# A change to a kernel

A Trainium2 kernel in Tile for eight cores. Each change is traced through the code before it is run; then its result is given, and at the end why.

## The inputs

From the reference program:

~~~python
D_MODEL = 1024
BATCH = 1
SEQ = 512
DEPTH = 2
CHUNK = 64
EPS = 1e-6
ROPE_THETA = 10000.0
A_WIDTH = 512
A_GROUPS = 4
A_GROUP_DIM = A_WIDTH // A_GROUPS
A_BLOCK = 128
B_HEADS = 4
B_HEAD_DIM = 128
B_WIDTH = B_HEADS * B_HEAD_DIM
IDX_HEADS = 8
IDX_DIM = 64
TOPK_MAX = 256
Q_BLOCK = 128
SPLIT_SIZES = (A_WIDTH, A_WIDTH, A_WIDTH,
               B_WIDTH, B_WIDTH, B_WIDTH, B_WIDTH,
               IDX_HEADS * IDX_DIM, IDX_DIM, IDX_HEADS,
               D_MODEL, D_MODEL)
IN_WIDTH = sum(SPLIT_SIZES)
kernel_name = "hybrid_gmlp_dsa_gated_trunk"
_drawn_inputs = setup_float32
def setup_float32(seed: int = 0) -> dict:
    key = jax.random.key(0)
    ks = jax.random.split(key, 16)
    f32 = jnp.float32
    nrm = lambda k, shape, scale: jax.random.normal(k, shape, f32) * scale
    return {
        "x": jax.random.normal(ks[0], (BATCH, SEQ, D_MODEL), f32),
        "norm_g": 1.0 + nrm(ks[1], (DEPTH, D_MODEL), 0.02),
        "w_in": nrm(ks[2], (DEPTH, D_MODEL, IN_WIDTH), D_MODEL ** -0.5),
        "gate_b": nrm(ks[3], (DEPTH, 2, D_MODEL), 0.02),
        "a_ln_g": 1.0 + nrm(ks[4], (DEPTH, A_WIDTH), 0.02),
        "a_ln_b": nrm(ks[5], (DEPTH, A_WIDTH), 0.02),
        "a_ws": nrm(ks[6], (DEPTH, A_GROUPS, A_BLOCK, A_BLOCK), A_BLOCK ** -0.5),
        "a_bs": 1.0 + nrm(ks[7], (DEPTH, A_GROUPS, A_BLOCK), 0.02),
        "q_norm_g": 1.0 + nrm(ks[8], (DEPTH, B_HEAD_DIM), 0.02),
        "k_norm_g": 1.0 + nrm(ks[9], (DEPTH, B_HEAD_DIM), 0.02),
        "w_oa": nrm(ks[10], (DEPTH, A_WIDTH, D_MODEL), A_WIDTH ** -0.5),
        "w_ob": nrm(ks[11], (DEPTH, B_WIDTH, D_MODEL), B_WIDTH ** -0.5),
        "w_out": nrm(ks[12], (DEPTH, D_MODEL, D_MODEL), D_MODEL ** -0.5),
    }
def setup_float32(seed=0):
    import zlib
    import numpy as np
    out = dict(_drawn_inputs(seed))
    spreads = {}
    factors = {'norm_g': 3.473,
     'gate_b': 8.0,
     'a_ln_g': 8.0,
     'a_ln_b': 8.0,
     'a_bs': 8.0,
     'q_norm_g': 8.0,
     'k_norm_g': 8.0}
    for name, (base, spread) in spreads.items():
        noise = np.random.default_rng([zlib.crc32(name.encode()), seed]).standard_normal(out[name].shape)
        drawn = base * np.exp(spread * noise) if base else spread * noise
        out[name] = __import__('jax').numpy.asarray(drawn.astype(out[name].dtype))
    for name, factor in factors.items():
        out[name] = (out[name] * factor).astype(out[name].dtype)
    return out
def setup_inputs():
    return {k: jnp.asarray(v).astype(jnp.bfloat16) for k, v in setup_float32(0).items()}
~~~

## The kernel

This version passes the check below.

~~~python
import numpy as np
import ml_dtypes
import concourse.bass as bass
from concourse import mybir
from concourse.kernels.custom_comms.operand import get_peer_info
from concourse.libnrt import ArmIdentity
AF = mybir.ActivationFunctionType
ALU = mybir.AluOpType
AX = mybir.AxisListType
BF = mybir.dt.bfloat16
F16 = mybir.dt.float16
F32 = mybir.dt.float32
I32 = mybir.dt.int32
EPS = 1e-6
NEG = -1.0e30
NEGT = -1.0e29
GONE = -3.0e38
GROUPS = [list(range(8))]
ROUNDS = 11
OUT = range(0, 8, 2)
C_U, C_V, C_Z, C_BQ, C_BK, C_BV, C_BZ, C_IQ, C_GA, C_GB = (
    0, 512, 1024, 1536, 2048, 2560, 3072, 3584, 4168, 5192)
def input_shard_spec():
    return {"x": (None, ("core_a", "core_b", "hbm"), None)}
def _tables():
    pos = np.arange(512, dtype=np.float32)
    def rope(dim):
        inv = (10000.0 ** (-np.arange(0, dim, 2, dtype=np.float32) / dim)).astype(np.float32)
        ang = pos[:, None] * inv[None, :]
        return np.cos(ang).astype(np.float32), np.sin(ang).astype(np.float32)
    ci, si = rope(64)
    cq, sq = rope(128)
    core = np.zeros((8, 128, 140), np.float32)
    p = np.arange(128)
    f = p % 32
    sgn = np.where((p % 64) < 32, -1.0, 1.0).astype(np.float32)
    for c in range(8):
        rows = slice(64 * c, 64 * c + 64)
        core[c, :, 0:64] = ci[rows, :][:, f].T
        core[c, :, 64:128] = si[rows, :][:, f].T * sgn[:, None]
        core[c, :, 128] = np.where((c % 2 == 0) & (p >= 64), 0.0, 1.0)
        core[c, c // 4, 130] = 1.0
        core[c, :, 131:139] = np.where(np.arange(8) > c, NEG, 0.0)
    rq = np.zeros((128, 2, 4, 64), np.float32)
    for n in range(4):
        rq[:, 0, n, :] = cq[128 * n:128 * n + 128]
        rq[:, 1, n, :] = sq[128 * n:128 * n + 128]
    return core, rq.reshape(128, 512).astype(np.float16)
class InOrder:
    def __init__(self, tc, eng):
        self.tc, self.eng, self.last = tc, eng, None
    def chain(self, ins):
        if self.last is not None:
            after(self.tc, ins, self.last, mybir.DependencyClass.NoSync)
        self.last = ins
    def __getattr__(self, name):
        fn = getattr(self.eng, name)
        def call(*args, **kw):
            i = fn(*args, **kw)
            self.chain(i.ins)
            return i
        return call
def after(tc, later, earlier, kind=mybir.DependencyClass.Sync):
    reason = mybir.DependencyReason.DATA if kind == mybir.DependencyClass.Sync else mybir.DependencyReason.SCHED_ONLY
    tc.add_manual_dep(later, earlier.name, mybir.DependencyInfo(kind, reason))
def kernel(tc, ins, outs):
    nc = tc.nc
    out = outs[0]
    core_np, rq_np = _tables()
    core_t = nc.inline_tensor(core_np, "t_core")
    rq_t = nc.inline_tensor(rq_np, "t_rq")
    pid = nc.sync.partition_id()
    pida = nc.scalar.partition_id()
    V, A, G, T, S = (InOrder(tc, e) for e in (nc.vector, nc.scalar, nc.gpsimd, nc.tensor, nc.sync))
    with tc.sbuf_pool(name="sb", bufs=1) as sb, tc.sbuf_pool(name="wk", bufs=1) as wk, tc.psum_pool(name="ps", bufs=8) as ps:
        def bank(shape, dt=F32, tag="t"):
            return ps.tile(shape, dt, name="bk_" + tag, tag=tag, bufs={"c": 3, "t": 2, "s": 1, "d": 1}[tag])
        def st(shape, dt, name):
            return sb.tile(shape, dt, name=name)
        def bc(ap, shape):
            return ap.to_broadcast(shape)
        G_ = [None]
        def load(t, src):
            i = S.dma_start(out=t, in_=src)
            if G_[0] is not None:
                after(tc, i.ins, G_[0])
        xn = st([64, 1024], BF, "xn")
        load(xn[:], ins["x"][0])
        vec = st([16, 128], BF, "vec")
        sel = st([128, 2, 2, 64], BF, "sel")
        perm = st([128, 2, 2, 32], BF, "perm")
        qkr = st([2, 2, 128], BF, "qkr")
        eyeb = st([128, 128], BF, "eyeb")
        eye16 = st([128, 128], F16, "eye16")
        onesb = st([128, 128], BF, "onesb")
        gbr = st([4, 128], BF, "gbr")
        core = st([128, 140], F32, "core")
        adm = st([128, 8], BF, "adm")
        rq = st([128, 2, 4, 64], F16, "rq")
        W = [{}, {}]
        def weights(l):
            d, w = W[l], ins["w_in"][l]
            rows = "(a p) n -> p a n"
            def tile(key, shape, name=None):
                if key not in d:
                    d[key] = wk.tile(shape, BF, name=name or key)
                return d[key]
            def cols(key, col, n, name=None, o=0, tot=None, ks=slice(0, 8)):
                t = tile(key, [128, 8, tot or n], name)
                load(t[:, ks, o:o + n], w[128 * ks.start:128 * ks.stop, col].rearrange(rows, p=128))
            if l:
                yield lambda: cols("idx", slice(C_IQ + 512, C_IQ + 584), 72, o=512, tot=584)
            n = 512 if l else 584
            for h in range(2):
                yield lambda h=h: cols("idx", slice(C_IQ, C_IQ + n), n, tot=584, ks=slice(4 * h, 4 * h + 4))
                if l == 0 and h == 0:
                    yield lambda: load(vec[0:16, :], ins["norm_g"][:, :].rearrange("l (k p) -> (l k) p", p=128))
            def small0():
                load(core[:], core_t[bass.ds(pid, 1)].rearrange("o p f -> p (o f)"))
                load(qkr[0:1, :, :], ins["q_norm_g"][:, :])
                load(qkr[1:2, :, :], ins["k_norm_g"][:, :])
                for l in range(2):
                    load(gbr[2 * l:2 * l + 2, :], ins["gate_b"][l].rearrange("a n -> (a n)")[bass.ds(pid * 256, 256)].rearrange("(j p) -> j p", p=128))
            if l == 0:
                yield small0
            cv = bass.ds(pid * 128 + (pid + 4) // 8 * (C_BV - C_V + 512) * -1 + C_BV, 128)
            def small():
                load(rq[:], rq_t[:, :].rearrange("p (a n d) -> p a n d", a=2, n=4))
            yield lambda: cols("vq", bass.ds(pid * 128 + C_BQ, 128), 128, o=128, tot=256)
            if l == 0:
                yield small
            def small2():
                t = tile("ws", [64, 4, 128])
                load(t[:], ins["a_ws"][l, :, bass.ds((pid % 2) * 64, 64), :].rearrange("g i j -> i g j"))
                t = tile("row", [1, 1280])
                load(t[:, 768:1280], ins["a_ln_g"][l:l + 1, :])
                load(t[:, 0:512], ins["a_ln_b"][l:l + 1, :])
                load(t[:, 512:768].rearrange("o (g i) -> o g i", g=4), ins["a_bs"][l:l + 1, :, bass.ds((pid % 2) * 64, 64)])
            yield lambda: cols("vq", cv, 128, tot=256)
            yield lambda: cols("uz", bass.ds(pid * 256 + (pid + 6) // 8 * 512 + pid // 4 * 1536, 256), 256)
            yield small2
            yield lambda: cols("g", bass.ds(pid * 256 + C_GA, 256), 256)
            def ow(key, a, b, n):
                t = tile(key, [128, n, 1024], f"{key}{l}")
                load(t[:, a:b, :], ins[key][l, 128 * a:128 * b, :].rearrange(rows, p=128))
            for h in range(2):
                yield lambda h=h: ow("w_oa", 2 * h, 2 * h + 2, 4)
            for h in range(2):
                yield lambda h=h: ow("w_out", h, h + 1, 8)
            for h in range(2):
                yield lambda h=h: ow("w_ob", 2 * h, 2 * h + 2, 4)
            for a, b in ((2, 4), (4, 5), (5, 6), (6, 8)):
                yield lambda a=a, b=b: ow("w_out", a, b, 8)
        todo = [*weights(0), *weights(1)]
        def pump(n, gate):
            G_[0] = gate.ins if isinstance(gate, bass.BassInstruction) else gate
            for _ in range(n):
                if todo:
                    todo.pop(0)()
        pump(6, None)
        V.memset(onesb[:], 1.0)
        G.affine_select(out=eyeb[:], in_=onesb[:], pattern=[[-1, 128]], compare_op=ALU.is_equal, fill=0.0, base=0, channel_multiplier=1)
        G.tensor_copy(out=eye16[:], in_=eyeb[:])
        ones2 = st([128, 256], BF, "ones2")
        V.memset(ones2[:], 1.0)
        G.affine_select(out=sel[:], in_=ones2[:].rearrange("p (a h j) -> p a h j", a=2, h=2), pattern=[[-64, 2], [0, 2], [-1, 64]], compare_op=ALU.is_equal, fill=0.0, base=0, channel_multiplier=1)
        G.affine_select(out=perm[:], in_=ones2[:, 0:128].rearrange("p (a h j) -> p a h j", a=2, h=2), pattern=[[-64, 2], [32, 2], [-1, 32]], compare_op=ALU.is_equal, fill=0.0, base=-32, channel_multiplier=1)
        selb = sel[:].rearrange("p a h j -> p (a h j)")
        permb = perm[:].rearrange("p a h j -> p (a h j)")
        eyeb, eye16, onesb = eyeb[:], eye16[:], onesb[:]
        ones32 = st([64, 128], F32, "ones32")
        V.memset(ones32[:], 1.0)
        ones16 = st([64, 128], BF, "ones16")
        V.memset(ones16[:], 1.0)
        mhalf = st([128, 4], F32, "mhalf")
        V.memset(mhalf[:], -0.5)
        warm = st([128, 512], BF, "warm")
        V.memset(warm[:], 1.0)
        def heat(dst, n, gate=None):
            for i in range(n):
                m = T.matmul(dst, lhsT=warm[:, 0:128], rhs=warm[:, 0:dst.shape[-1]], start=True, stop=True, skip_group_check=True)
                if gate is not None and i == 0:
                    after(tc, m.ins, gate.ins)
        hb = bank([128, 512], tag="s")
        heat(hb[:], 4)
        xT = st([128, 8, 64], F32, "xT")
        x1 = st([128, 8, 64], F32, "x1T")
        pv = bank([128, 16], BF)
        vecT = st([128, 16], F32, "vecT")
        gbh = st([128, 4], F32, "gbh")
        yA = [st([64, 8, 256], BF, f"yA{q}") for q in range(len(OUT))]
        for l in range(2):
            d = W[l]
            def wt(shape, dt, name):
                return wk.tile(shape, dt, name=name)
            kiT = wt([128, 8, 64], F16, "kiT")
            hA = [wt([128, 4, 8, 64], F16, f"hA{q}") for q in range(2)]
            kvA = wt([128, 8, 512], F16, "kvA")
            qvA = wt([128, 8, 128], F16, "qvA")
            g1 = wt([128, 8, 128], F16, "g1")
            g2 = wt([128, 8, 128], F16, "g2")
            shared = [kiT[:], hA[0][:], qvA[:], kvA[:], g1[:], g2[:], hA[1][:]] + ([y[:] for y in yA] if l else [])
            with tc.collective(replica_groups=GROUPS, shared_outs=shared, sems=len(shared)) as cc:
                def send(i, dst, src, pat):
                    n0 = len(nc.cur_bb.bb.instructions)
                    inc = cc.remote_dma_broadcast_einops(dst, src, remote_sem=cc.sems[i], **pat)
                    trig = [t for t in nc.cur_bb.bb.instructions[n0:] if "Trigger" in type(t).__name__][-1]
                    G.chain(trig)
                    cc.wait_inc(cc.sems[i], inc, acquire=[dst])
                    return trig
                GATHER = dict(repeat="R p f -> S p R f")
                hT = wt([128, 8, 64], F16, "hT")
                if l == 0:
                    hi = hT
                    ss = wt([64, 2], F32, "ss")
                    sqj = wt([64, 1024], BF, "sqj")
                    A.activation(out=sqj[:, 0:512], in_=xn[:, 0:512], func=AF.Square, accum_out=ss[:, 0:1])
                    V.scalar_tensor_tensor(out=sqj[:, 512:1024], in0=xn[:, 512:1024], scalar=1.0, in1=xn[:, 512:1024], op0=ALU.mult, op1=ALU.mult, accum_out=ss[:, 1:2])
                    ms = wt([64, 1], F32, "ms")
                    V.tensor_scalar(out=ms[:], in0=ss[:, 1:2], scalar1=1.0 / 1024, scalar2=EPS, op0=ALU.mult, op1=ALU.add)
                    V.scalar_tensor_tensor(out=ms[:], in0=ss[:, 0:1], scalar=1.0 / 1024, in1=ms[:], op0=ALU.mult, op1=ALU.add)
                    rstd = wt([64, 1], F32, "rstd")
                    G.tensor_tensor(out=rstd[:], in0=ms[:], in1=mhalf[0:64, 0:1], op=ALU.pow)
                    heat(hb[:], 6)
                    dg = [wt([64, 64], BF, f"dg{q}") for q in range(2)]
                    V.tensor_scalar(out=dg[0][:], in0=eyeb[0:64, 0:64], scalar1=rstd[:], scalar2=None, op0=ALU.mult)
                    V.scalar_tensor_tensor(out=dg[1][:], in0=eyeb[0:64, 0:64], scalar=rstd[:], in1=dg[0][:], op0=ALU.mult, op1=ALU.subtract)
                    ph = bank([128, 8, 64], tag="c")
                    for k in range(8):
                        for q in range(2):
                            T.matmul(ph[:, k, :], lhsT=xn[:, k * 128:k * 128 + 128], rhs=dg[q][:], start=(q == 0), stop=(q == 1))
                    T.transpose(pv[:, 0:16], vec[0:16, :], eyeb[0:16, 0:16])
                    A.copy(vecT[:, 0:16], pv[:, 0:16])
                    pb = bank([128, 8, 64], BF, tag="c")
                    for k in range(8):
                        T.transpose(pb[:, k, :], xn[:, k * 128:k * 128 + 128], eyeb[0:64, 0:64])
                    pr1 = bank([128, 64])
                    for q in range(2):
                        T.matmul(pr1[:], lhsT=ones16[:], rhs=dg[q][:], start=(q == 0), stop=(q == 1))
                    pgb = bank([128, 4], BF)
                    T.transpose(pgb[:], gbr[:], eyeb[0:4, 0:4])
                    r1b = wt([128, 64], F32, "r1b")
                    A.copy(xT[:], pb[:])
                    A.copy(r1b[:], pr1[:])
                    A.activation(out=gbh[:], in_=pgb[:], func=AF.Copy, scale=0.5)
                    for hf in range(2):
                        o = slice(4 * hf, 4 * hf + 4)
                        V.tensor_tensor(out=hT[:, o, :], in0=ph[:, o, :], in1=bc(vecT[:, o].unsqueeze(2), [128, 4, 64]), op=ALU.mult)
                    send(1, hA[0][:], hT[:, 0:4, :], dict(repeat="R p k i -> S p k R i"))
                    c12 = wt([64, 2], F32, "c12")
                    gr = wt([128, 8, 64], F32, "gr")
                else:
                    hi = wt([128, 8, 64], F16, "hi")
                    sq = wt([128, 8, 64], BF, "sq")
                    xg = wt([128, 8, 64], F32, "xg")
                    hb = bank([128, 512], tag="s")
                    for hf in range(2):
                        o = slice(4 * hf, 4 * hf + 4)
                        A.activation(out=sq[:, o, :], in_=xT[:, o, :], func=AF.Square)
                        V.tensor_tensor(out=hi[:, o, :], in0=xT[:, o, :], in1=gr[:, o, :], op=ALU.mult)
                        G.tensor_tensor(out=xg[:, o, :], in0=xT[:, o, :], in1=gr[:, o, :], op=ALU.mult)
                    heat(hb[:], 2)
                    pss = bank([64, 1])
                    for k in range(8):
                        T.matmul(pss[:], lhsT=sq[:, k, :], rhs=onesb[:, 0:1], start=(k == 0), stop=(k == 7))
                    ms = wt([64, 1], F32, "ms")
                    rstd = wt([64, 1], F32, "rstd")
                    dg = wt([64, 64], F32, "dg")
                    prs = bank([128, 64])
                wi = d["idx"]
                pk = bank([128, 72], tag="c")
                pi = [bank([128, 128], tag="c") for _ in range(2)]
                def proj(h, *bb):
                    for b in bb:
                        for k in range(4 * h, 4 * h + 4):
                            if b == 0:
                                for s in range(2):
                                    T.matmul(pk[64 * s:64 * s + 64, 0:64], lhsT=wi[:, k, 512:576], rhs=hi[:, k, :], start=(k == 0), stop=(k == 7), skip_group_check=True)
                            elif b < 5:
                                T.matmul(pi[b // 3][:, (b - 1) % 2 * 64:(b - 1) % 2 * 64 + 64], lhsT=wi[:, k, 128 * b - 128:128 * b], rhs=hi[:, k, :], start=(k == 0 and b % 2 == 1), stop=(k == 7), skip_group_check=True)
                            else:
                                for s in range(2):
                                    T.matmul(pk[64 * s:64 * s + 64, 64:72], lhsT=hi[:, k, :], rhs=wi[:, k, 576:584], start=False, stop=(k == 7), skip_group_check=True)
                xi = wt([128, 320], F16, "xi")
                t1 = wt([128, 5, 64], F32, "t1")
                t2 = wt([128, 5, 64], F32, "t2")
                qk16 = wt([128, 5, 64], F16, "qk16")
                pkr = bank([128, 64])
                proj(0, 0)
                proj(1, 0)
                qk2 = wt([2, 128], BF, "qk2")
                V.tensor_scalar(out=qk2[:], in0=qkr[:, l, :], scalar1=core[0:2, 130:131], scalar2=None, op0=ALU.mult)
                if l:
                    pump(1, V.tensor_scalar(out=ms[:], in0=pss[:], scalar1=c12[:, 0:1], scalar2=c12[:, 1:2], op0=ALU.mult, op1=ALU.add))
                    G.tensor_tensor(out=rstd[:], in0=ms[:], in1=mhalf[0:64, 0:1], op=ALU.pow)
                gs = wt([128, 128], F32, "gs")
                gt = wt([128, 128], F32, "gt")
                if l == 0:
                    V.tensor_copy(adm[:], core[:, 131:139])
                A.copy(xi[:, 256:320], pk[:, 0:64])
                V.tensor_tensor(out=t1[:, 4, :], in0=pk[:, 0:64], in1=core[:, 0:64], op=ALU.mult)
                if l == 0:
                    proj(0, 1)
                    proj(1, 1)
                T.matmul(pkr[:], lhsT=permb, rhs=xi[:, 256:320], start=True, stop=True)
                V.tensor_tensor(out=t2[:, 4, :], in0=pkr[:], in1=core[:, 64:128], op=ALU.mult)
                if l:
                    V.tensor_scalar(out=dg[:], in0=eyeb[0:64, 0:64], scalar1=rstd[:], scalar2=None, op0=ALU.mult)
                if l:
                    heat(hb[:], 3)
                    T.matmul(prs[:], lhsT=ones32[:], rhs=dg[:], start=True, stop=True)
                    V.tensor_tensor(out=t1[:, 4, :], in0=t1[:, 4, :], in1=t2[:, 4, :], op=ALU.add)
                    prb = wt([128, 64], F32, "prb")
                    iki = V.tensor_tensor(out=qk16[:, 4, :], in0=t1[:, 4, :], in1=prs[:], op=ALU.mult)
                    V.tensor_tensor(out=hT[:, 0:4, :], in0=xg[:, 0:4, :], in1=bc(prs[:].unsqueeze(1), [128, 4, 64]), op=ALU.mult)
                    A.copy(prb[:], prs[:])
                else:
                    iki = ild = V.tensor_tensor(out=qk16[:, 4, :], in0=t1[:, 4, :], in1=t2[:, 4, :], op=ALU.add)
                qs = [slice(0, 2), slice(2, 4)]
                def rope(q, t, src, o):
                    V.tensor_tensor(out=t[:, qs[q], :], in0=src[:, 0:128].rearrange("p (b i) -> p b i", b=2), in1=bc(core[:, o:o + 64].unsqueeze(1), [128, 2, 64]), op=ALU.mult)
                if l:
                    proj(0, 1)
                    proj(0, 2)
                    proj(1, 1)
                else:
                    proj(0, 2)
                proj(1, 2)
                A.copy(xi[:, 0:128], pi[0][:])
                rope(0, t1, pi[0], 0)
                for b in (3, 4):
                    proj(0, b)
                    proj(1, b)
                proj(0, 5)
                proj(1, 5)
                A.copy(xi[:, 128:256], pi[1][:, 0:128])
                iw = wt([128, 8], F32, "iw")
                A.copy(iw[:], pk[:, 64:72])
                rope(1, t1, pi[1], 0)
                send(0, kiT[:], qk16[:, 4, :], GATHER)
                if l:
                    send(1, hA[0][:], hT[:, 0:4, :], dict(repeat="R p k i -> S p k R i"))
                    ild = G.tensor_tensor(out=hT[:, 4:8, :], in0=xg[:, 4:8, :], in1=bc(prb[:].unsqueeze(1), [128, 4, 64]), op=ALU.mult)
                pump(6, ild)
                send(6, hA[1][:], hT[:, 4:8, :], dict(repeat="R p k i -> S p k R i"))
                for q in range(2):
                    pir = bank([128, 128], tag="c")
                    T.matmul(pir[:], lhsT=permb, rhs=xi[:, 128 * q:128 * q + 128], start=True, stop=True)
                    rope(q, t2, pir, 64)
                    V.tensor_tensor(out=qk16[:, qs[q], :], in0=t1[:, qs[q], :], in1=t2[:, qs[q], :], op=ALU.add)
                wd = wt([128, 8, 128], F16, "wd")
                for h in (0, 1, 4, 6):
                    A.activation(out=wd[:, h, :], in_=eye16, func=AF.Copy, scale=iw[:, h:h + 1])
                for e, hs in ((V, (2, 3)), (G, (5, 7))):
                    for h in hs:
                        e.tensor_scalar(out=wd[:, h, :], in0=eye16, scalar1=iw[:, h:h + 1], scalar2=None, op0=ALU.mult)
                pq = [bank([128, 2, 128], tag="t") for _ in range(2)]
                def vqproj(dst, o, rs, first, h):
                    for n in rs:
                        for k in range(4 * h, 4 * h + 4):
                            T.matmul(dst(n), lhsT=hA[h][:, k % 4, 2 * n:2 * n + 2, :].rearrange("p r i -> p (r i)"), rhs=d["vq"][:, k, o:o + 128], start=(k == 0 and n in first), stop=(k == 7), skip_group_check=True)
                order = [(0, 2), (1, 3), (4, 6), (5, 7)]
                rl = wt([128, 8, 256], F16, "rl")
                pS2 = bank([128, 512], tag="s")
                pS = pS2[:, 0:256]
                if l:
                    heat(pS2[:], 1)
                pgs = pS2[:, 256:384]
                T.matmul(pgs, lhsT=onesb[0:2, :], rhs=qk2[:], start=True, stop=True)
                T.matmul(pS[:], lhsT=eyeb, rhs=bc(adm[:].unsqueeze(2), [128, 8, 32]), start=True, stop=False)
                for bi, hs in enumerate(order):
                    psc = bank([128, 2, 256], tag="c" if bi < 3 else "d")
                    s = hs[0] % 2
                    for j, h in enumerate(hs):
                        for kh in range(2):
                            T.matmul(psc[64 * kh:64 * kh + 64, j, :], lhsT=qk16[64 * s:64 * s + 64, h // 2, :],
                                     rhs=kiT[64 * s:64 * s + 64, :, kh::2], start=True, stop=True)
                    if bi % 2 == 0:
                        irl = A.activation(out=rl[:, 2 * bi:2 * bi + 2, :], in_=psc[:], func=AF.Relu)
                    else:
                        irl = V.tensor_scalar(out=rl[:, 2 * bi:2 * bi + 2, :], in0=psc[:], scalar1=0.0, scalar2=None, op0=ALU.max)
                A.copy(gs[:], pgs)
                A.activation(out=gt[:, 0:64], in_=pgs[:, 64:128], func=AF.Copy, scale=-1.0)
                junk1 = wt([128, 1], F32, "junk1")
                A.activation(out=junk1[:], in_=mhalf[:, 0:1], func=AF.Gelu_apprx_tanh)
                vt = bank([128, 2, 512], tag="d")
                pvv = vt[:, 0, :].rearrange("p (n c) -> p n c", n=4)
                ptq = vt[:, 1, :].rearrange("p (n c) -> p n c", n=4)
                def qproj(q, h):
                    vqproj(lambda n: pq[q][:, n % 2, :], 128, range(2 * q, 2 * q + 2), (0, 2), h)
                qproj(0, 0)
                if l == 0:
                    qproj(1, 0)
                for bi in range(4):
                    for j in range(2):
                        T.matmul(pS[:], lhsT=wd[:, order[bi][j], :], rhs=rl[:, 2 * bi + j, :], start=False, stop=(bi == 3 and j == 1))
                if l:
                    qproj(1, 0)
                m8 = wt([128, 128], F32, "m8")
                sw = wt([128, 128], F32, "sw")
                cur = wt([128, 256], F32, "cur")
                def rounds():
                    for r in range(16):
                        src = pS if r == 0 else cur
                        im = V.max(out=m8[:, 8 * r:8 * r + 8], in_=src[:])
                        if r < ROUNDS - 1:
                            V.match_replace(out=cur[:], in_to_replace=m8[:, 8 * r:8 * r + 8], in_values=src[:], imm_value=GONE)
                        yield im
                top = rounds()
                def topk(n):
                    for _ in range(n):
                        im = next(top)
                    return im
                def swap(copy, a, b):
                    for o in range(2):
                        copy(sw[64 * o:64 * o + 64, a:b], m8[64 - 64 * o:128 - 64 * o, a:b])
                def both(n):
                    a = 128 - n
                    V.scalar_tensor_tensor(out=mm[:, a:n], in0=m8[:, a:n], scalar=NEGT, in1=sw[:, a:n][:, ::-1], op0=ALU.max, op1=ALU.max)
                def least(n):
                    V.tensor_reduce(out=thr[:], in_=mm[:, 128 - n:n], axis=AX.X, op=ALU.min)
                rg = wt([128, 2, 4, 2, 64], F16, "rg")
                G.tensor_tensor(out=rg[:, 0], in0=bc(rq[:, 0].unsqueeze(2), [128, 4, 2, 64]), in1=bc(gs[:].rearrange("p (t d) -> p t d", t=2).unsqueeze(1), [128, 4, 2, 64]), op=ALU.mult)
                for t, src in enumerate((gt, gs)):
                    G.tensor_tensor(out=rg[:, 1, :, t, :], in0=rq[:, 1], in1=bc(src[:, 0:64].unsqueeze(1), [128, 4, 64]), op=ALU.mult)
                xq = wt([128, 4, 2, 64], F16, "xq")
                ss4 = wt([128, 4], F32, "ss4")
                junk = wt([128, 128], F32, "junk")
                for q in range(2):
                    qproj(q, 1)
                    for n in range(2):
                        A.activation(out=junk[:], in_=pq[q][:, n, :], func=AF.Square, accum_out=ss4[:, 2 * q + n:2 * q + n + 1])
                    A.copy(xq[:, 2 * q:2 * q + 2].rearrange("p n t d -> p n (t d)"), pq[q][:])
                G.tensor_scalar(out=ss4[:], in0=ss4[:], scalar1=1.0 / 128, scalar2=EPS, op0=ALU.mult, op1=ALU.add)
                rs4 = wt([128, 4], F32, "rs4")
                G.tensor_tensor(out=rs4[:], in0=ss4[:], in1=mhalf[:], op=ALU.pow)
                for h in range(2):
                    vqproj(lambda n: pvv[:, n, :], 0, range(4), (0,), h)
                topk(3)
                u1 = wt([128, 4, 2, 64], F16, "u1")
                u2 = wt([128, 4, 2, 64], F16, "u2")
                V.tensor_tensor(out=u1[:], in0=xq[:], in1=rg[:, 0], op=ALU.mult)
                V.tensor_tensor(out=u2[:], in0=xq[:, :, ::-1, :], in1=rg[:, 1], op=ALU.mult)
                dq = wt([128, 4, 128], F16, "dq")
                for n in range(2):
                    A.activation(out=dq[:, n, :], in_=eye16, func=AF.Copy, scale=rs4[:, n:n + 1])
                for n in range(2, 4):
                    V.tensor_scalar(out=dq[:, n, :], in0=eye16, scalar1=rs4[:, n:n + 1], scalar2=None, op0=ALU.mult)
                gu = [wt([128, 8, 2, 64], F16, f"gu{q}") for q in range(2)]
                def gate(a, pg=None, ks=range(8)):
                    pg = bank([128, 8, 64], tag="c") if pg is None else pg
                    for k in ks:
                        lt = d[("g", "uz")[a // 2]][:, k, a % 2 * 128:a % 2 * 128 + 128]
                        T.matmul(pg[:], lhsT=lt, rhs=hA[k // 4][:, k % 4, :, :], start=(k == 0), stop=(k == 7))
                    return pg
                def evac(a, pg):
                    if a < 2:
                        return A.activation(out=gu[1][:, :, a, :], in_=pg[:], func=AF.Tanh, bias=gbh[:, 2 * l + a:2 * l + a + 1], scale=0.5)
                    return A.copy(gu[0][:, :, a - 2, :], pg[:])
                pw = bank([128, 4, 64], BF)
                for g in range(4):
                    T.transpose(pw[:, g, :], d["ws"][:, g, :], eyeb[0:64, 0:64])
                pg2 = gate(2, ks=range(2))
                wT = wt([128, 4, 64], BF, "wT")
                for n in range(4):
                    for u in (u1, u2):
                        T.matmul(ptq[:, n, :], lhsT=u[:, n].rearrange("p t d -> p (t d)"), rhs=dq[:, n, :], start=(u is u1), stop=(u is u2))
                qv = wt([128, 4, 2, 128], F16, "qv")
                kv = wt([128, 512], F16, "kv")
                sela = vt[:, bass.ds(1 - pida // 4, 1), :].rearrange("p o (n c) -> p (o n) c", n=4)
                A.copy(qv[:], bc(sela.unsqueeze(2), [128, 4, 2, 128]))
                iqt = A.copy(kv[:], vt[:, bass.ds(pida // 4, 1), :].rearrange("p o c -> p (o c)"))
                send(2, qvA[:], qv[:].rearrange("p n t c -> p (n t) c"), dict(rearrange="R p S f -> S p R f"))
                send(3, kvA[:], kv[:], GATHER)
                pump(1, iqt)
                A.activation(out=wT[:], in_=pw[:], func=AF.Copy, scale=core[:, 128:129])
                evac(2, gate(2, pg2, range(2, 8)))
                plg = bank([128, 512])
                T.matmul(plg[:], lhsT=onesb[0:1, :], rhs=d["row"][:, 768:1280], start=True, stop=True)
                psr = bank([1, 256])
                T.matmul(psr[:], lhsT=onesb[:, 0:1], rhs=wT[:].rearrange("p g i -> p (g i)"), start=True, stop=True)
                lng = wt([128, 4, 128], BF, "lng")
                srow = wt([1, 256], F16, "srow")
                A.copy(srow[:], psr[:])
                A.copy(lng[:].rearrange("p g c -> p (g c)"), plg[:])
                pg3 = gate(3)
                kvA4 = kvA[:].rearrange("p r (n c) -> p r n c", n=4)
                gv = [g[:].rearrange("p r (a i) -> p (r a) i", a=2) for g in (g1, g2)]
                vg = wt([128, 512], F32, "vg")
                s1 = wt([128, 4], F32, "s1")
                vsq = wt([128, 512], BF, "vsq")
                vn = wt([128, 512], F32, "vn")
                qo = wt([128, 4, 64], F16, "qo")
                A.copy(qo[:], qvA[:, 0:4, bass.ds(pida % 2 * 64, 64)])
                A.activation(out=vg[:].rearrange("p (r c) -> p r c", r=4), in_=qvA[:, 4:8, :], func=AF.Gelu_apprx_tanh, accum_out=s1[:, 0:1])
                G.tensor_scalar(out=s1[:, 0:1], in0=s1[:, 0:1], scalar1=-1.0 / 512, scalar2=None, op0=ALU.mult)
                A.activation(out=vsq[:], in_=vg[:], func=AF.Square, bias=s1[:, 0:1], accum_out=s1[:, 1:2])
                ig = evac(3, pg3)
                pump(4, ig)
                send(4, g1[:], gu[0][:].rearrange("p s a i -> p s (a i)"), dict(rearrange="R p S f -> S p R f"))
                A.activation(out=vn[:], in_=vg[:], func=AF.Identity, bias=s1[:, 0:1])
                A.activation(out=junk1[:], in_=mhalf[:, 0:1], func=AF.Exp)
                G.tensor_scalar(out=s1[:, 1:2], in0=s1[:, 1:2], scalar1=1.0 / 512, scalar2=EPS, op0=ALU.mult, op1=ALU.add)
                G.tensor_tensor(out=s1[:, 2:3], in0=s1[:, 1:2], in1=mhalf[:, 0:1], op=ALU.pow)
                pm = bank([128, 4, 64])
                T.matmul(pm[:], lhsT=onesb[0:1, :], rhs=d["row"][:, 512:768], start=True, stop=False, skip_group_check=True)
                for g in range(4):
                    T.matmul(pm[:, g, :], lhsT=d["row"][:, 128 * g:128 * g + 128], rhs=srow[:, 64 * g:64 * g + 64], start=False, stop=False, skip_group_check=True)
                pg0 = gate(0, ks=range(5))
                wr = wt([128, 4, 64], F16, "wr")
                G.tensor_scalar(out=wr[:], in0=wT[:], scalar1=s1[:, 2:3], scalar2=None, op0=ALU.mult)
                vn2 = wt([128, 4, 128], F16, "vn2")
                G.tensor_tensor(out=vn2[:], in0=vn[:].rearrange("p (g c) -> p g c", g=4), in1=lng[:], op=ALU.mult)
                ua = wt([128, 4, 64], F32, "ua")
                tu = wt([128, 4, 64], F16, "tu")
                zt = wt([128, 4, 64], F16, "zt")
                usz = wt([128, 4, 64], F32, "usz")
                zs = wt([128, 4, 64], F32, "zs")
                zu = wt([128, 4, 64], F32, "zu")
                L = [bank([128, 2, 512], tag="d")[:, 0, :], bank([128, 512], tag="c")[:]]
                def logits(*hps):
                    for hp in hps:
                        for j in range(2):
                            T.matmul(L[hp][64 * j:64 * j + 64, :], lhsT=qo[:, 2 * hp + j, :], rhs=kvA[:, 4 + 2 * hp + j, :], start=True, stop=False, skip_group_check=True)
                def select():
                    for hp in range(2):
                        for kh in range(2):
                            T.matmul(L[hp][:, kh::2], lhsT=selb[:, 128 * kh:128 * kh + 128], rhs=mb[:], start=False, stop=(kh == 1), skip_group_check=True)
                mix = wt([128, 4, 64], F32, "mix")
                mm = wt([128, 128], F32, "mm")
                thr = wt([128, 1], F32, "thr")
                miss = wt([128, 1], BF, "miss")
                nmiss = wt([1, 1], I32, "nmiss")
                pmiss = pS2[0:1, 384:385]
                n = 8 * ROUNDS
                topk(ROUNDS - 4)
                edge = wt([128, 1], F32, "edge")
                for o in range(2):
                    V.tensor_copy(edge[64 * o:64 * o + 64, :], m8[64 - 64 * o:128 - 64 * o, 128 - n:129 - n])
                topk(1)
                V.scalar_tensor_tensor(out=miss[:], in0=edge[:], scalar=NEGT, in1=m8[:, n - 1:n], op0=ALU.max, op1=ALU.is_le)
                T.matmul(pmiss, lhsT=miss[:], rhs=onesb[:, 0:1], start=True, stop=True)
                swap(V.tensor_copy, 128 - n, n)
                logits(0, 1)
                mb = wt([128, 256], BF, "mb")
                def mask():
                    return V.tensor_scalar(out=mb[:], in0=pS[:], scalar1=thr[:], scalar2=NEG, op0=ALU.is_lt, op1=ALU.mult)
                both(n)
                V.tensor_copy(nmiss[:], pmiss)
                least(n)
                imb = mask()
                gate(0, pg0, range(5, 7))
                select()
                more = nc.values_load(nmiss[:], engines=[mybir.EngineType.DVE, mybir.EngineType.PE], min_val=0, max_val=128, skip_runtime_bounds_check_because="a count of 128 flags")
                held = V.last, T.last
                with tc.If(more != 0):
                    V.last = T.last = None
                    for r in range(ROUNDS, 16):
                        V.match_replace(out=cur[:], in_to_replace=m8[:, 8 * r - 8:8 * r], in_values=cur[:], imm_value=GONE)
                        V.max(out=m8[:, 8 * r:8 * r + 8], in_=cur[:])
                    swap(V.tensor_copy, 0, 128)
                    both(128)
                    least(128)
                    logits(0, 1)
                    mask()
                    select()
                V.last, T.last = held
                T.matmul(pS2[0:1, 385:386], lhsT=onesb[:, 0:1], rhs=onesb[:, 0:1], start=True, stop=True)
                gate(0, pg0, range(7, 8))
                pg1 = gate(1, ks=range(3))
                for g in range(4):
                    T.matmul(pm[:, g, :], lhsT=vn2[:, g, :], rhs=wr[:, g, :], start=False, stop=True, skip_group_check=True)
                gate(1, pg1, range(3, 6))
                sc = 128 ** -0.5
                P = wt([128, 2, 512], F16, "P")
                mx = wt([128, 2], F32, "mx")
                nb = wt([128, 2], F32, "nb")
                zz = wt([128, 2], F32, "zz")
                rz = wt([128, 2], F32, "rz")
                ya = wt([128, 4, 64], F16, "ya")
                m1 = wt([128, 8, 64], F16, "m1")
                def gated(dst, p, a, hf):
                    o = slice(4 * hf, 4 * hf + 4)
                    return V.scalar_tensor_tensor(out=dst[:, o, :], in0=gv[1][:, 8 * a + 4 * hf:8 * a + 4 * hf + 4, :], scalar=1.0, in1=p, op0=ALU.add, op1=ALU.mult)
                gu_, gz, gbz = (gv[0][:, 4 * i:4 * i + 4, :] for i in range(3))
                A.activation(out=zt[:], in_=gz, func=AF.Tanh, scale=0.5)
                A.activation(out=zs[:], in_=gbz, func=AF.Tanh, scale=0.5)
                A.activation(out=ua[:], in_=gu_, func=AF.Square)
                evac(0, pg0)
                G.tensor_tensor(out=usz[:], in0=gu_, in1=gz, op=ALU.mult)
                G.tensor_tensor(out=zu[:], in0=zs[:], in1=gbz, op=ALU.mult)
                G.tensor_tensor(out=zs[:], in0=zu[:], in1=gbz, op=ALU.add)
                for hp in range(2):
                    V.reduce_max(out=mx[:, hp:hp + 1], in_=L[hp], axis=AX.X)
                    V.tensor_scalar(out=nb[:, hp:hp + 1], in0=mx[:, hp:hp + 1], scalar1=-sc, scalar2=None, op0=ALU.mult)
                V.scalar_tensor_tensor(out=ua[:], in0=ua[:], scalar=1.0 / 0.044715, in1=gu_, op0=ALU.add, op1=ALU.mult)
                V.scalar_tensor_tensor(out=mix[:], in0=zt[:], scalar=1.0, in1=pm[:], op0=ALU.add, op1=ALU.mult)
                for hp in range(2):
                    A.activation(out=P[:, hp, :], in_=L[hp], func=AF.Exp, scale=sc, bias=nb[:, hp:hp + 1], accum_out=zz[:, hp:hp + 1])
                dz = wt([128, 2, 128], F16, "dz")
                PT = wt([128, 2, 4, 128], F16, "PT")
                po = bank([128, 4, 64], tag="s")
                yb = wt([128, 4, 64], F16, "yb")
                pt = {}
                def turn(hp):
                    pt[hp] = bank([128, 4, 128], F16)
                    for n in range(4):
                        T.transpose(pt[hp][:, n, :], P[:, hp, 128 * n:128 * n + 128], eye16)
                turn(0)
                gate(1, pg1, range(6, 8))
                A.activation(out=tu[:], in_=ua[:], func=AF.Tanh, scale=(2.0 / np.pi) ** 0.5 * 0.044715)
                igt = evac(1, pg1)
                pump(6 if l == 0 else 3, igt)
                send(5, g2[:], gu[1][:].rearrange("p s a i -> p s (a i)"), dict(rearrange="R p S f -> S p R f"))
                V.tensor_copy(PT[:, 0], pt[0][:])
                V.reciprocal(out=rz[:, 0:1], in_=zz[:, 0:1])
                turn(1)
                V.scalar_tensor_tensor(out=usz[:], in0=tu[:], scalar=1.0, in1=usz[:], op0=ALU.add, op1=ALU.mult)
                V.tensor_copy(PT[:, 1], pt[1][:])
                V.reciprocal(out=rz[:, 1:2], in_=zz[:, 1:2])
                V.scalar_tensor_tensor(out=ya[:], in0=mix[:], scalar=1.0 / 64, in1=usz[:], op0=ALU.mult, op1=ALU.mult)
                for hp in range(2):
                    A.activation(out=dz[:, hp, :], in_=eyeb, func=AF.Copy, scale=rz[:, hp:hp + 1])
                if l == 0:
                    G.tensor_tensor(out=gr[:], in0=bc(vecT[:, 8:16].unsqueeze(2), [128, 8, 64]), in1=bc(r1b[:].unsqueeze(1), [128, 8, 64]), op=ALU.mult)
                    G.tensor_tensor(out=c12[:, 1:2], in0=rstd[:], in1=rstd[:], op=ALU.mult)
                    G.tensor_scalar(out=c12[:, 0:1], in0=c12[:, 1:2], scalar1=1.0 / 1024, scalar2=None, op0=ALU.mult)
                    G.tensor_scalar(out=c12[:, 1:2], in0=c12[:, 1:2], scalar1=EPS, scalar2=None, op0=ALU.mult)
                poa = bank([128, 8, 64], tag="c")
                for h in range(4):
                    for n in range(4):
                        T.matmul(po[:, h, :], lhsT=kvA4[:, h, n, :], rhs=PT[:, h // 2, n, 64 * (h % 2):64 * (h % 2) + 64], start=(h == 0 and n == 0), stop=(n == 3), skip_group_check=True)
                rzb = bank([128, 2, 128])
                for b in range(8):
                    if b == 2:
                        T.matmul(rzb[:], lhsT=onesb, rhs=dz[:], start=True, stop=True)
                    for k in range(4):
                        T.matmul(poa[:, b, :], lhsT=d["w_oa"][:, k, 128 * b:128 * b + 128], rhs=ya[:, k, :], start=(k == 0), stop=(k == 3))
                V.tensor_tensor(out=zs[:], in0=zs[:], in1=rzb[:].rearrange("p a (h i) -> p (a h) i", h=2), op=ALU.mult)
                V.scalar_tensor_tensor(out=yb[:], in0=po[:], scalar=1.0 / 32, in1=zs[:], op0=ALU.mult, op1=ALU.mult)
                for hf in range(2):
                    gated(m1, poa[:, 4 * hf:4 * hf + 4, :], 0, hf)
                pob = [bank([128, 4, 64]) for _ in range(2)]
                m2 = wt([128, 8, 64], F16, "m2")
                for hf in range(2):
                    for b in range(4):
                        for k in range(4):
                            T.matmul(pob[hf][:, b, :], lhsT=d["w_ob"][:, k, 512 * hf + 128 * b:512 * hf + 128 * b + 128], rhs=yb[:, k, :], start=(k == 0), stop=(k == 3))
                    gated(m2, pob[hf][:], 1, hf)
                    V.tensor_tensor(out=m2[:, 4 * hf:4 * hf + 4, :], in0=m2[:, 4 * hf:4 * hf + 4, :], in1=m1[:, 4 * hf:4 * hf + 4, :], op=ALU.add)
                if l == 0:
                    px = [bank([128, 4, 64], tag="c") for _ in range(2)]
                    def outp(kk, bb):
                        for b in bb:
                            for k in kk:
                                T.matmul(px[b // 4][:, b % 4, :], lhsT=d["w_out"][:, k, 128 * b:128 * b + 128], rhs=m2[:, k, :], start=(b % 4 == 0 and k == 0), stop=(k == 7), skip_group_check=True)
                    outp(range(4), range(8))
                    outp(range(4, 6), range(8))
                    for hf in range(2):
                        outp(range(6, 8), range(4 * hf, 4 * hf + 4))
                        V.scalar_tensor_tensor(out=x1[:, 4 * hf:4 * hf + 4, :], in0=px[hf][:], scalar=8.0, in1=xT[:, 4 * hf:4 * hf + 4, :], op0=ALU.mult, op1=ALU.add)
                    xT = x1
                else:
                    ids = [ArmIdentity(k, n=512) for k in range(512)]
                    place = {(a.node_id_4, a.logical): a.pa for a in ids}
                    to = {int(a): get_peer_info(a.pa, place[a.node_id_4, a.logical - a.logical % 8]) for a in ids}
                    yT = wt([128, 8, 64], BF, "yT")
                    px = [bank([128, 2, 64], tag=tag) for tag in "cccs"]
                    yo = []
                    def outy(q, kk):
                        for b in range(2):
                            for k in kk:
                                T.matmul(px[q][:, b, :], lhsT=d["w_out"][:, k, 128 * (OUT[q] + b):128 * (OUT[q] + b) + 128], rhs=m2[:, k, :], start=(b == 0 and k == 0), stop=(k == 7), skip_group_check=True)
                    def added(q):
                        o = slice(OUT[q], OUT[q] + 2)
                        V.scalar_tensor_tensor(out=yT[:, o, :], in0=px[q][:], scalar=8.0, in1=xT[:, o, :], op0=ALU.mult, op1=ALU.add)
                    def rows(q):
                        py = bank([64, 256], BF)
                        for b in range(2):
                            T.transpose(py[:, 128 * b:128 * b + 128], yT[:, OUT[q] + b, :], eyeb)
                        yo.append(wt([64, 256], BF, f"yo{q}"))
                        V.tensor_copy(yo[q][:], py[:])
                    for q in range(3):
                        outy(q, range(4))
                    outy(0, range(4, 8))
                    added(0)
                    outy(1, range(4, 8))
                    rows(0)
                    added(1)
                    outy(2, range(4, 8))
                    rows(1)
                    added(2)
                    outy(3, range(8))
                    rows(2)
                    added(3)
                    rows(3)
                    for q in range(len(OUT)):
                        for arm in tc.SwitchCoreId([mybir.EngineType.Pool], n=512):
                            me = arm.logical % 8
                            p = to[int(arm)]
                            if q == 0:
                                for j in range(len(OUT)):
                                    cc.remote_dma(yA[j][:, me, :], yo[j][:], remote_sem=cc.sems[7 + j], pid=p.peer_pid, routing_id=p.peer_routing_id, dma_engine_mask=p.peer_dma_mask)
                            if me == 0:
                                total = sum(bin(to[int(arm) // 8 * 8 + i].peer_dma_mask).count("1") for i in range(8))
                                cc.wait_inc(cc.sems[7 + q], total, acquire=[yA[q][:]])
        S.last = None
        with tc.If(pid == 0):
            for y, b in zip(yA, OUT):
                S.dma_start(out=out[0, :, 128 * b:128 * b + 256].rearrange("(r i) c -> i r c", r=8), in_=y[:])
~~~

## The check

Each version is built for the chip and then run in the instruction-level simulator with its race detector on. The run must end, and the outputs must be finite and agree with the reference within bounds. A version can fail by a data race, a semaphore race, a deadlock, NaN or inf, wrong values, a read of memory that it has not written, or a refusal by the build. The simulator fills memory that was never written with NaN and refuses most reads of bytes that still belong to an earlier tile. Tile gives a tile its slot at its first write; tiles of one tag take their slots in the order in which the code first writes them, while other ready work may be reordered; a deadlock over slots is found when the kernel is built. The race detector takes semaphore waits and drains, with what follows from them, as order. Queue order serves between TensorE's matmuls and transposes, except in the row-tile case below; on another engine it does not order a compute instruction's write after an earlier compute instruction's read, whatever the distance. It also counts as data races, when nothing orders them, two engines on one PSUM bank and 32-partition quadrant, reads included; two matmuls from different row tiles of one tiling mode into one bank and quadrant; and two Pool instructions in which different Q7 cores both read or both write the same 16 partitions, the cores being counted from each operand's start partition. A wait on an engine's compute instruction covers its earlier compute instructions. Most reads of SBUF or PSUM bytes last written under another tensor's name are refused, padding included.

## Change 1, to the kernel above

~~~diff
--- before.py
+++ after.py
@@ -130,8 +130,8 @@
             if l == 0:
                 yield small
             def small2():
-                t = tile("ws", [64, 4, 128])
-                load(t[:], ins["a_ws"][l, :, bass.ds((pid % 2) * 64, 64), :].rearrange("g i j -> i g j"))
+                t = tile("ws", [32, 4, 2, 128])
+                load(t[:].rearrange("i g t j -> i g (t j)"), ins["a_ws"][l, :, bass.ds((pid % 2) * 64, 64), :].rearrange("g (i t) j -> i g (t j)", t=2))
                 t = tile("row", [1, 1280])
                 load(t[:, 768:1280], ins["a_ln_g"][l:l + 1, :])
                 load(t[:, 0:512], ins["a_ln_b"][l:l + 1, :])
@@ -457,9 +457,10 @@
                     if a < 2:
                         return A.activation(out=gu[1][:, :, a, :], in_=pg[:], func=AF.Tanh, bias=gbh[:, 2 * l + a:2 * l + a + 1], scale=0.5)
                     return A.copy(gu[0][:, :, a - 2, :], pg[:])
-                pw = bank([128, 4, 64], BF)
+                pw = bank([128, 4, 2, 32], BF)
                 for g in range(4):
-                    T.transpose(pw[:, g, :], d["ws"][:, g, :], eyeb[0:64, 0:64])
+                    for t in range(2):
+                        T.transpose(pw[:, g, t, :], d["ws"][:, g, t, :], eyeb[0:32, 0:32])
                 pg2 = gate(2, ks=range(2))
                 wT = wt([128, 4, 64], BF, "wT")
                 for n in range(4):
@@ -473,7 +474,7 @@
                 send(2, qvA[:], qv[:].rearrange("p n t c -> p (n t) c"), dict(rearrange="R p S f -> S p R f"))
                 send(3, kvA[:], kv[:], GATHER)
                 pump(1, iqt)
-                A.activation(out=wT[:], in_=pw[:], func=AF.Copy, scale=core[:, 128:129])
+                A.activation(out=wT[:].rearrange("p g (i t) -> p g t i", t=2), in_=pw[:], func=AF.Copy, scale=core[:, 128:129])
                 evac(2, gate(2, pg2, range(2, 8)))
                 plg = bank([128, 512])
                 T.matmul(plg[:], lhsT=onesb[0:1, :], rhs=d["row"][:, 768:1280], start=True, stop=True)
~~~

### Trace

1. Hunks.
   - Hunk 1: tile "ws" goes from [64, 4, 128] to [32, 4, 2, 128] BF, from 1024 to 2048 bytes a partition. Its load pairs rows as `(i t)`.
   - Hunk 2: `pw` (tag "t", one bank) becomes [128, 4, 2, 32] BF. Four transposes on 64 partitions become eight on 32.
   - Hunk 3: the ScalarE copy into `wT` writes through `"p g (i t) -> p g t i"`. No semaphore, tag or buffer count changes.

2. Load shapes. The source `a_ws[l, :, ds((pid % 2) * 64, 64), :]` is [4, 64, 128] with element steps 16384, 128, 1. Splitting 64 as (32, 2) gives i step 256 and t step 128. Does `(t j)` merge? Step 128 over 128 elements of step 1 is one run of 256, so yes. The source is [32, 4, 256]. The destination is [32, 4, 256] with partition i in dim 0 and g step 256. Dim 0 alone steps partitions, as the Trainium skill requires on the SBUF side. The runs are 512 bytes and dtypes match, so SP can issue it.

3. Contents by hand. ws[0, g, 0] is row 0, ws[0, g, 1] is row 1, ws[17, g, 1] is row 35 and ws[31, g, 1] is row 63. All 32 × 1024 elements are written, so the transposes find no unwritten byte.

4. Transposes. `T.transpose(pw[:, g, t, :], d["ws"][:, g, t, :], eyeb[0:32, 0:32])`: the input is [32, 128], the identity [32, 32] and the output [128, 32], BF to BF. Could the packed-pair rule for 2-byte transposes misplace data? Starts are (64g + 32t) × 2 bytes: 0, 64, 128, through 448. Each is a multiple of 4, with unit step and even count 32, so every element lands at its own address.

5. Does one transpose spoil another in the bank? The Trainium skill says a 2-byte transpose clears the bank's written bits and overwrites, leaving other data. Nothing accumulates in `pw`, so the eight results stay.

6. Row tiles: could eight narrower transposes count as two row tiles meeting in one bank? Each input and the identity start at partition 0, so all use row tile 0. TensorE queue order serves among them. The bank's other tenants under tag "t" are separate tiles whose release Tile waits on.

7. Evacuation. `in_=pw[:]` is [128, 4, 2, 32]. The output view of `wT` is [128, 4, 2, 32] with steps 64, 1, 2. Element (p, g, t, i) goes to wT[p, g, 2i + t]. Checks: pw[g, 0, 0], row 0, goes to column 0; pw[g, 1, 17], row 35, to column 35; pw[g, 1, 31], row 63, to column 63. The old order is restored, and all 64 columns per g are written.

8. Is that operand legal? Partition plus three free dims, a bf16 read of PSUM at an aligned address, and an SBUF write with a 4-byte step. The narrow-write rule concerns PSUM destinations only. The scale `core[:, 128:129]` acts on partition j, which is unchanged.

9. Consumers. `psr` reads `wT` flat and `wr` multiplies it by `s1`; both see the same layout. `pm` gets its bias from `row` columns 512:768 in natural row order, which agrees.

10. Names. The new loop sets kernel-scope `t`. `small2`, `tile`, `rope` and `load` have their own `t`, and the earlier `for t, src` loop has finished. Nothing later reads the outer `t`.

11. Layer 1. The "ws" slot is shared by both layers with the same shape. The layer 1 load waits for the layer 0 transposes through the tile release. Those precede it on a path that needs nothing from the load, so no new slot cycle appears.

12. Space, with tiles rounded to 32 bytes a partition. `sb`: 12768 + 16384 for `yA` = 29152. Weights: idx 9344, vq, uz and g 12288, ws 2048, row 2560, the six output weight tiles 65536 = 91776. Remaining `wk` tiles: 87808 for large ones, 256 for `qk2`, 544 for seventeen small ones = 88608. The sum is 209536. The usable space is about 208 KiB, leaving about 3,300. The extra 1024 fits.

13. TensorE neighbours: `pg2` follows in another bank with tag "c", and the ScalarE copy waits on all eight writes as accesses of `pw`. No order is lost.

14. Weighing: no fault was found. The riskiest access is the interleaved write to `wT`, closed by `"p g (i t) -> p g t i"` matching the load's `g (i t) j`. Space is the remaining, smaller doubt. The forecast is a pass.

Verdict before the run: it passes the check (chance of passing: 92 in 100).

### Result

The version passed the check.

## Why change 1 passed

A near version read memory that it had not written, or went out of bounds:

~~~text
concourse.bass_interp.WorkerFailure: Worker process crashed during simulation: 1 (exit code 1), 2 (exit code 1), 3 (exit code 1), 4 (exit code 1), 5 (exit code 1), 6 (exit code 1), 7 (exit code 1), 8 (exit code 1)
Worker 1 raised ValueError: ws_327: access pattern [[8192, 4], [1, 8192]] at element offset 0, with 2-byte elements, spans bytes [0, 16384) of each partition, counted from the tensor's first byte there, but the tensor's bytes there are [0, 512). On trn2 a run past the end does not wrap into the next partition: it lands on whatever is allocated after the tensor in the same one. Keep the access inside the tensor, or allocate one tensor that covers the whole range
[cut]
~~~

From that version to this one:

~~~diff
--- before.py
+++ after.py
@@ -131,6 +131,6 @@
                 yield small
             def small2():
-                t = tile("ws", [128, 2, 128])
-                load(t[:].rearrange("(g i) t j -> g i (t j)", g=4), ins["a_ws"][l, :, bass.ds((pid % 2) * 64, 64), :].rearrange("g (i t) j -> g i (t j)", t=2))
+                t = tile("ws", [32, 4, 2, 128])
+                load(t[:].rearrange("i g t j -> i g (t j)"), ins["a_ws"][l, :, bass.ds((pid % 2) * 64, 64), :].rearrange("g (i t) j -> i g (t j)", t=2))
                 t = tile("row", [1, 1280])
                 load(t[:, 768:1280], ins["a_ln_g"][l:l + 1, :])
@@ -458,7 +458,8 @@
                         return A.activation(out=gu[1][:, :, a, :], in_=pg[:], func=AF.Tanh, bias=gbh[:, 2 * l + a:2 * l + a + 1], scale=0.5)
                     return A.copy(gu[0][:, :, a - 2, :], pg[:])
-                pw = bank([128, 2, 128], BF)
-                for t in range(2):
-                    T.transpose(pw[:, t, :], d["ws"][:, t, :], eyeb)
+                pw = bank([128, 4, 2, 32], BF)
+                for g in range(4):
+                    for t in range(2):
+                        T.transpose(pw[:, g, t, :], d["ws"][:, g, t, :], eyeb[0:32, 0:32])
                 pg2 = gate(2, ks=range(2))
                 wT = wt([128, 4, 64], BF, "wT")
@@ -474,5 +475,5 @@
                 send(3, kvA[:], kv[:], GATHER)
                 pump(1, iqt)
-                A.activation(out=wT[:].rearrange("p g (i t) -> p t (g i)", t=2), in_=pw[:], func=AF.Copy, scale=core[:, 128:129])
+                A.activation(out=wT[:].rearrange("p g (i t) -> p g t i", t=2), in_=pw[:], func=AF.Copy, scale=core[:, 128:129])
                 evac(2, gate(2, pg2, range(2, 8)))
                 plg = bank([128, 512])
~~~

The place that could most easily break is the load's SBUF destination. The new pairing of rows must keep the partition in dim 0 and nowhere else. `t = tile("ws", [32, 4, 2, 128])` with `t[:].rearrange("i g t j -> i g (t j)")` does so: i is the partition, and g steps 256 elements inside a row of 1024 elements, 2048 bytes.

The near version shows what this prevents. Its tile was `[128, 2, 128]`, a row of 256 elements or 512 bytes, viewed as `"(g i) t j -> g i (t j)"`. That split the partitions over g and i. g then steps 32 rows of 256, which is 8192 elements, and i, t and j merge into one run of 8192. The message prints exactly `[[8192, 4], [1, 8192]]`, spanning bytes [0, 16384) where the tensor has [0, 512).

The deciding rule is in the message and in the Trainium skill's page on DMA: an SBUF-side pattern takes its partition from dim 0 only, and a run past the row's end does not wrap into the next partition.

The later lines agree with the layout. `eyeb[0:32, 0:32]` fits 32 partitions, and `"p g (i t) -> p g t i"` sends row 2i + t back to column 2i + t.

On a chip. No chip run of this version is shown, and a pass in the simulator leaves that open.

The trace in hindsight. The forecast was right. Step 2 decided it: it asked which dimension steps partitions in the load's destination and closed that with the `[32, 4, 256]` view, the point on which the near version fell. Step 10 is wrong in one name: the function `tile` has no `t` of its own, while `cols` and `ow`, which it does not list, have one. Its conclusion stands, since nothing later reads the outer `t`. Recounted: `ws` 2048 bytes a partition, transpose starts 0 to 448, columns 0, 35 and 63, and the space total 29152 + 91776 + 88608 = 209536, which leaves about 3,300 of about 212,800. Step 14 ranked the `wT` write as riskiest; that access is sound, though the neighbour's failure lay in the load. The result settles the doubt about space that step 14 left open.

To carry over. When a DMA load regroups rows of an SBUF tile, check that dim 0 of the SBUF view alone carries the partitions. A rearrangement that splits the partition axis over two dims turns the second into a run along one partition.
